# A change to a kernel

A Trainium2 kernel in raw Bass. Each change is traced through the code before it is run; then its result is given, and at the end why.

## The inputs

From the reference program:

~~~python
D_MODEL = 1024
BATCH = 1
SEQ = 512
DEPTH = 2
GRID_W = 64
N_MIXERS = 2
NA_HEADS = 16
NA_HEAD_DIM = D_MODEL // NA_HEADS
NA_KH = 8
NA_KW = 16
DA_HEADS = 8
DA_HEAD_DIM = D_MODEL // (2 * DA_HEADS)
Q_BLOCK = 128
T5_BUCKETS = 32
T5_MAX_DIST = 128
D_FF = 2816
CONV_WIDTH = 3
PLE_DIM = 256
N_NORMS = 5
N_A_LAYERS = (DEPTH + 1) // 2
N_B_LAYERS = DEPTH // 2
EPS = 1e-6
DEPTH_2 = 1
CHUNK = 64
HEAD_DIM = 64
N_MIX_HEADS = D_MODEL // HEAD_DIM
MLA_HEADS = N_MIX_HEADS // 4
RWKV_HEADS = (N_MIX_HEADS - MLA_HEADS) // 2
GDN_HEADS = N_MIX_HEADS - MLA_HEADS - RWKV_HEADS
RWKV_WIDTH = RWKV_HEADS * HEAD_DIM
MLA_WIDTH = MLA_HEADS * HEAD_DIM
GDN_WIDTH = GDN_HEADS * HEAD_DIM
MIX_WIDTH = RWKV_WIDTH + MLA_WIDTH + GDN_WIDTH
RWKV_DECAY_LORA = 64
RWKV_ICLR_LORA = 64
RWKV_GATE_LORA = 128
RWKV_GN_EPS = 64e-5
MLA_NOPE_DIM = 64
MLA_ROPE_DIM = 32
MLA_QK_DIM = MLA_NOPE_DIM + MLA_ROPE_DIM
MLA_V_DIM = HEAD_DIM
MLA_Q_LORA = 256
MLA_KV_LORA = 128
ROPE_BASE = 10000.0
def setup_inputs(seed=0):
    out = dict(first_inputs(seed))
    for name, value in second_inputs(seed + 1).items():
        if name != "x":
            out[name + "_2"] = value
    return out
def setup_inputs(seed=0):
    import zlib
    import numpy as np
    out = dict(_drawn_inputs(seed))
    spreads = {}
    factors = {'t5_table': 3.665,
     'ffn_conv_b': 3.503,
     'rwkv_w2_2': 8.0,
     'rwkv_a0_2': 8.0,
     'rwkv_k_k_2': 2.976,
     'rwkv_k_a_2': 2.774,
     'rwkv_gn_g_2': 8.0,
     'rwkv_gn_b_2': 53.357,
     'mla_q_norm_g_2': 8.0,
     'mla_w_uq_2': 2.777,
     'mla_kv_norm_g_2': 8.0,
     'mla_q_qk_g_2': 8.0,
     'mla_k_qk_g_2': 8.0,
     'gdn_o_norm_g_2': 7.171,
     'ln_ffn_g_2': 4.636,
     'rwkv_r_k_2': 2.807}
    for name, (base, spread) in spreads.items():
        noise = np.random.default_rng([zlib.crc32(name.encode()), seed]).standard_normal(out[name].shape)
        drawn = base * np.exp(spread * noise) if base else spread * noise
        out[name] = jnp.asarray(drawn.astype(out[name].dtype))
    for name, factor in factors.items():
        out[name] = (out[name] * factor).astype(out[name].dtype)
    return out
~~~

## The kernel

This version passes the check below. Parts that the changes do not touch are left out, as marked.

~~~python
import math
from contextlib import ExitStack
import numpy as np
import concourse.bass as bass
from concourse import mybir
F32 = mybir.dt.float32
F32R = mybir.dt.float32r
I32 = mybir.dt.int32
ALU = mybir.AluOpType
ACT = mybir.ActivationFunctionType
AX = mybir.AxisListType
LN_EXP = "natural_log_exp_and_others"
P = 128
S = 512
# ... lines 15 to 18 left out
NA_HEADS, NA_KH, NA_KW = 16, 8, 16
QC = 16
NB = GRID_W // QC
KC = 32
KEY_BASE = [min(max(QC * b - NA_KW // 2, 0), GRID_W - KC) for b in range(NB)]
BIAS_W = 48
# ... lines 25 to 34 left out
MIX_T = 3
MLA_HEADS, MLA_QK, MLA_NOPE, MLA_ROPE = 4, 96, 64, 32
GN_EPS = 64e-5
IN_T = 27
# ... lines 39 to 46 left out
def _params():
    at = 0
    for name, n in ([(f"g{i}{j}", DT) for i in range(2) for j in range(5)]
                    + [(f"cw{i}{j}", FT) for i in range(2) for j in range(3)] + [(f"cb{i}", FT) for i in range(2)]
                    + [("q_scale", 3 * DT), ("subln", 1), ("ln_mix", DT), ("ln_ffn", DT), ("mu", 11), ("w0", MIX_T), ("a0", MIX_T),
# ... lines 52 to 124 left out
class Program:
# ... lines 126 to 138 left out
    def c(self, name, rows=slice(0, P)):
        at, n = CONSTS[name]
        return self.const[rows, at:at + n]
    def p(self, name, j=0, rows=slice(0, P)):
        return self.par[rows, PARAMS[name] + j:PARAMS[name] + j + 1]
# ... lines 144 to 157 left out
class Stage:
# ... lines 159 to 176 left out
    def ps(self, name, shape):
        return self.ctx.enter_context(self.k.nc.psum_tensor(f"{self.name}_{name}", shape, F32))
class Splitter:
    def __init__(self, k, st, rhs_tiles, rhs_slots=None):
# ... lines 181 to 187 left out
    def round_chunk(self, act, turn, c):
# ... lines 189 to 192 left out
        act.activation(self.w_hi[:, c % 2, :], k.ring[:, g % RING, :], ACT.Copy).then_inc(self.w_rounded, 1)
# ... lines 194 to 198 left out
    def round_rhs(self, act, src, slot):
        act.activation(self.r_hi[:, slot, :], src, ACT.Copy).then_inc(self.rhs_rounded, 1)
# ... lines 201 to 204 left out
    def multiply(self, pe, psum, c, block, rhs_slot, start, stop):
        cols = slice(block * P, block * P + P)
# ... lines 207 to 231 left out
class Front:
    def __init__(self, k, st, splitter, rhs=None, pre=None, post=None, post_summed=False):
        self.k, self.s, self.rhs, self.pre, self.post, self.post_summed = k, splitter, rhs, pre, post, post_summed
        self.own_squares = 0 if post_summed or not post else DT
        if pre:
            self.ms = st.ps("ms", [P, 2, S])
# ... lines 238 to 244 left out
    def scalar(self, act):
        k, s = self.k, self.s
        if self.pre:
            act.preload_act_table_set(LN_EXP)
        s.round_chunk(act, 0, 0)
        if self.post:
# ... lines 251 to 254 left out
            act.activation(k.rstd[:, :], self.ms[:, 0, :], ACT.Ln, scale=1.0 / D, bias=k.eps[:, 0:1]).then_inc(self.lned, 1)
            act.wait_ge(self.lned, 1)
            act.activation(self.r1[:, :], k.rstd[:, :], ACT.Exp, scale=-0.5).then_inc(self.r1_done, 1)
        for j in range(DT):
            if self.pre:
                if self.post:
                    act.wait_ge(self.added, j + 1)
                act.activation(s.r_hi[:, j, :], k.X[:, j, :], ACT.Copy, scale=k.p(self.pre, j)).then_inc(s.rhs_rounded, 1)
# ... lines 263 to 267 left out
    def scalar_rstd(self, act):
        k = self.k
        if self.pre:
# ... lines 271 to 274 left out
            act.activation(k.rstd[:, :], self.ms[:, 1, :], ACT.Ln, scale=1.0 / D, bias=k.eps[:, 0:1]).then_inc(self.lned, 1)
# ... lines 276 to 359 left out
def project(k, name, n_tiles, rhs, evacuation, pre=None, post=None, post_summed=False):
    with Stage(k, name) as st:
        sp_ = Splitter(k, st, DT)
        front = Front(k, st, sp_, rhs, pre, post, post_summed)
        acc = st.ps("acc", [P, 4, S])
# ... lines 365 to 414 left out
def accumulate(k, name, n_blocks, rhs, dst=None):
    with Stage(k, name) as st:
        sp_ = Splitter(k, st, n_blocks, 2)
        acc = st.ps("acc", [P, DT, S])
        tile_done = st.sem("tile_done")
        g0 = k.g
        with k.nc.Block() as block:
# ... lines 422 to 462 left out
            def _(act):
# ... lines 464 to 471 left out
                if dst is not None:
                    for o in range(1, DT, 2):
                        wait_tile(act, o)
                        act.activation(dst[:, o, :], acc[:, o, :], ACT.Copy)
# ... lines 476 to 485 left out
def copied_out(k, dst):
    def evacuation(st, acc, tile_done, bank_free):
        squared, gathered = st.sem("squared"), st.sem("gathered")
        def scalar(act, turn, j):
            tile_done(act, turn, j)
            act.activation(k.H[:, turn * 4 + j, :], acc[:, j % 4, :], ACT.Square).then_inc(squared, 1)
            act.activation(dst[:, turn * 4 + j, :], acc[:, j % 4, :], ACT.Copy).then_inc(bank_free, 1)
# ... lines 493 to 508 left out
def ffn_in_out(k, layer, mid):
    cw = [PARAMS[f"cw{layer}{j}"] for j in range(3)]
    cb = PARAMS[f"cb{layer}"]
    def evacuation(st, acc, tile_done, bank_free):
# ... lines 513 to 520 left out
        def vector(dve, turn, j):
            f, b = j // 2, j // 2 % 2
            def col(at):
# ... lines 524 to 532 left out
            dve.tensor_scalar(conv[:, b, :], gate[:, b, 1:S + 1], col(cw[1]), col(cb), ALU.mult, ALU.add).then_inc(step, 1)
            for side, at in ((0, 0), (1, 2)):
                dve.wait_ge(step, turn * 6 + (3 * f + 2 + side))
                dve.scalar_tensor_tensor(out=conv[:, b, :], in0=gate[:, b, at:at + S], scalar=col(cw[at]),
# ... lines 537 to 551 left out
def neighborhood(k, qkv, out):
    KEYS = GRID_H * KC
    with Stage(k, "na") as st:
# ... lines 555 to 558 left out
        bias = st.sb("bias", [P, 2, NB, KEYS])
# ... lines 560 to 565 left out
        s_ps = st.ps("s_ps", [P, 2, NB, KEYS])
        t_ps = st.ps("t_ps", [P, 2 * NB, P])
        o_ps = st.ps("o_ps", [P, NB, 64])
        ot_ps = st.ps("ot_ps", [P, NB, P])
# ... lines 570 to 576 left out
        def turn_out(act, pair):
            act.activation(out[:, pair, :].rearrange("p (r b c) -> p b r c", b=NB, c=QC),
                           ot_ps[:, :, :].rearrange("p b (r c) -> p b r c", c=QC), ACT.Copy).then_inc(ot_out, 1)
        with k.nc.Block() as block:
# ... lines 581 to 587 left out
            def _(pool):
                mask = k.c("na_mask").rearrange("p (b j) -> p b j", b=NB)
                for h in range(NA_HEADS):
# ... lines 591 to 599 left out
                    for b in range(NB):
                        at = KEY_BASE[b] - QC * b + BIAS_W - KC
                        ins = pool.tensor_tensor(bias[:, h % 2, b, :].rearrange("p (i j) -> p i j", j=KC),
# ... lines 603 to 606 left out
            def _(pe):
# ... lines 608 to 615 left out
                for h in range(NA_HEADS + 3):
                    if h < NA_HEADS:
                        rows = slice(64 * (h % 2), 64 * (h % 2) + 64)
# ... lines 619 to 621 left out
                        for b in range(NB):
                            mm = pe.matmul(s_ps[:, h % 2, b, :], qg[rows, h // 2 % 2, b, :],
                                           grid(8 + h // 2, rows, slice(KEY_BASE[b], KEY_BASE[b] + KC)),
# ... lines 625 to 655 left out
            def _(act):
                for n in range(NB * 2 * 2):
                    b, half, quad = n // 4, n // 2 % 2, n % 2
                    act.wait_ge(v_turned, n + 1)
                    act.activation(vt[:, b, half, 512 * quad:512 * quad + 512],
                                   t_ps[:, (n % 2) * 4:(n % 2) * 4 + 4, :].rearrange("p a b -> p (a b)"),
                                   ACT.Copy).then_inc(v_out, 1)
                for h in range(NA_HEADS + 1):
                    g = h - 1
                    if g >= 0:
# ... lines 666 to 668 left out
                        act.activation(et[:, g % 2, :, :], t_ps[:, :, :], ACT.Copy).then_inc(et_out, 1)
                    if h < NA_HEADS:
                        act.wait_ge(maxed, h + 1)
                        for b in range(NB):
                            act.activation(e[:, h % 2, b, :], e[:, h % 2, b, :], ACT.Exp, bias=nmax[:, h % 2, b:b + 1],
# ... lines 674 to 680 left out
            def _(dve):
# ... lines 682 to 690 left out
                for h in range(NA_HEADS + 2):
# ... lines 692 to 697 left out
                    if h < NA_HEADS:
# ... lines 699 to 702 left out
                        dve.tensor_tensor(e[:, h % 2, :, :], s_ps[:, h % 2, :, :], bias[:, h % 2, :, :],
# ... lines 704 to 715 left out
def differential(k, qkv, out):
    W = 896
    NBLK = DA_HEADS * TT
    with Stage(k, "da") as st:
# ... lines 720 to 738 left out
        s_ps = st.ps("s_ps", [P, 2, 2, S])
        t_ps = st.ps("t_ps", [P, TT, P])
        o_ps = st.ps("o_ps", [P, 2, S])
        m_ps = st.ps("m_ps", [P, S])
# ... lines 743 to 750 left out
        with k.nc.Block() as block:
# ... lines 752 to 764 left out
            def _(pe):
                pe.wait_ge(loaded, 32)
                for half in range(2):
                    pe.matmul(o_ps[0:DA_HEADS, half, :], table[:, :], k.c("onehot", slice(0, T5_BUCKETS))[:, 512 * half:512 * half + 512],
# ... lines 769 to 783 left out
                for n in range(NBLK + 3):
                    if n < NBLK:
# ... lines 786 to 788 left out
                        for m in range(2):
                            rows = slice(64 * m, 64 * m + 64)
# ... lines 791 to 875 left out
            def _(act):
                act.preload_act_table_set(LN_EXP)
                act.wait_ge(prep, 2)
                act.activation(lexp[:, :], lsum[:, :], ACT.Exp).then_inc(lam_exped, 1)
                for half in range(2):
                    act.wait_ge(t5_ps, half + 1)
                    act.activation(t5[:, 512 * half:512 * half + 512], o_ps[0:DA_HEADS, half, :], ACT.Copy).then_inc(t5_out, 1)
                for n in range(2 * TT):
                    act.wait_ge(v_turned, n + 1)
                    act.activation(vt[:, n // 2, 512 * (n % 2):512 * (n % 2) + 512],
                                   t_ps[:, :, :].rearrange("p a b -> p (a b)"), ACT.Copy).then_inc(v_out, 1)
                def flip_copy(h, half):
# ... lines 888 to 890 left out
                    act.activation(rel[:, h % 2, half * W // 2:(half + 1) * W // 2], m_ps[:, 0:W // 2], ACT.Copy).then_inc(flip_out, 1)
                flip_copy(0, 0)
                flip_copy(0, 1)
                def head_out(h):
# ... lines 895 to 897 left out
                    act.activation(out[:, h, :], o_ps[:, h % 2, :], ACT.Copy).then_inc(o_out, 1)
                    act.wait_ge(o_out, h + 1)
                    act.activation(sq[:, h % 2, :], out[:, h, :], ACT.Square).then_inc(squared, 1)
                def mean_out(h):
# ... lines 902 to 904 left out
                    act.activation(ms[:, h % 4, :], m_ps[:, :], ACT.Copy, scale=1.0 / P).then_inc(ms_out, 1)
                def rsqrt(group):
                    act.wait_ge(ms_out, 4 * group + 4)
                    act.activation(ms[:, :, :], ms[:, :, :], ACT.Ln, bias=k.eps[:, 0:1]).then_inc(lned, 1)
                    act.wait_ge(lned, group + 1)
                    act.activation(ms[:, :, :], ms[:, :, :], ACT.Exp, scale=-0.5).then_inc(rs_done, 1)
                for n in range(NBLK + 3):
# ... lines 912 to 917 left out
                    if 0 <= g < NBLK:
# ... lines 919 to 921 left out
                        act.activation(wt[:, g % 2, :, :], t_ps[:, :, :], ACT.Copy).then_inc(wt_out, 1)
                    g = n - 1
                    if 0 <= g < NBLK:
                        act.wait_ge(inverted, 2 * g + 1)
                        act.activation(e[:, g % 2, 0, :], e[:, g % 2, 0, :], ACT.Copy, scale=inv[:, g % 2, 0:1]).then_inc(half_scaled, 1)
                    if n < NBLK:
                        act.wait_ge(maxed, n + 1)
                        for m in range(2):
                            act.activation(e[:, n % 2, m, :], e[:, n % 2, m, :], ACT.Exp, bias=nmax[:, n % 2, m:m + 1],
# ... lines 931 to 940 left out
def embedding_gate(k, layer, m):
    with Stage(k, f"ple{layer}") as st:
# ... lines 943 to 948 left out
        acc = st.ps("acc", [P, 4, S])
# ... lines 950 to 952 left out
        with k.nc.Block() as block:
# ... lines 954 to 972 left out
                for f in range(DT):
                    pe.wait_ge(scaled, f + 5) if f < 4 else pe.wait_ge(prod_done, f - 3)
                    c = DT + f // 4
                    pe.wait_ge(k.chunk_split, g0 + c + 1)
                    for b in range(PLE_T):
                        mm = sp_.multiply(pe, acc[:, f % 4, :], c, (f % 4) * PLE_T + b, DT + b, b == 0, b == PLE_T - 1)
                    mm.then_inc(proj_done if f % 4 < 3 else k.chunk_done, 1)
            def proj_wait(eng, f):
                if f % 4 < 3:
                    eng.wait_ge(proj_done, 3 * (f // 4) + f % 4 + 1)
                else:
                    eng.wait_ge(k.chunk_done, g0 + DT + f // 4 + 1)
            @block.vector
            def _(dve):
                front.vector(dve)
                for f in range(DT):
                    sp_.split_chunk(dve, 0, f + 2)
                    if f == 0:
                        front.vector_rstd(dve)
                        for b in range(PLE_T):
                            sp_.split_rhs(dve, pt[:, b, :], DT + b, DT + b + 1)
                    dve.wait_ge(k.chunk_done, g0 + f + 1)
                    if f >= 2:
                        dve.wait_ge(gated, f - 1)
                    dve.tensor_tensor(pre[:, f % 2, :], acc[:, f % 4, :], k.rstd[:, :], ALU.mult).then_inc(scaled, 1)
                for f in range(DT):
                    proj_wait(dve, f)
                    dve.wait_ge(gated, f + 1)
                    if f >= 2:
                        dve.wait_ge(added, f - 1)
                    dve.tensor_tensor(prod[:, f % 2, :], acc[:, f % 4, :], gate[:, f, :], ALU.mult).then_inc(prod_done, 1)
            @block.scalar
            def _(act):
                front.scalar(act)
                for f in range(DT):
                    sp_.round_chunk(act, 0, f + 2)
                    if f == 0:
                        front.scalar_rstd(act)
                        act.wait_ge(loaded, 16)
                        for b in range(PLE_T):
                            sp_.round_rhs(act, pt[:, b, :], DT + b)
                    act.wait_ge(scaled, f + 1)
                    act.activation(gate[:, f, :], pre[:, f % 2, :], ACT.Sigmoid).then_inc(gated, 1)
            @block.gpsimd
            def _(pool):
                front.gpsimd(pool)
                for f in range(DT):
                    pool.wait_ge(prod_done, f + 1)
                    pool.tensor_tensor(k.X[:, f, :], k.X[:, f, :], prod[:, f % 2, :], ALU.add).then_inc(added, 1)
        k.g += DT + 2
def layer(k, i):
    with ExitStack() as ctx:
        qkv = ctx.enter_context(k.nc.sbuf_tensor(f"qkv{i}", [P, 3 * DT, S], F32))
        project(k, f"qkv{i}", 3 * DT, None, scaled_out(k, qkv, "q_scale"), pre=f"g{i}0")
        (differential if i else neighborhood)(k, qkv, k.H)
    with ExitStack() as ctx:
        m = ctx.enter_context(k.nc.sbuf_tensor(f"m{i}", [P, DT, S], F32))
        project(k, f"wo{i}", DT, k.H, copied_out(k, m))
        with ExitStack() as inner:
            mid = inner.enter_context(k.nc.sbuf_tensor(f"mid{i}", [P, FT, S], F32))
            project(k, f"fin{i}", 2 * FT, None, ffn_in_out(k, i, mid), pre=f"g{i}2", post=(m, f"g{i}1"), post_summed=True)
            accumulate(k, f"fout{i}", FT, mid, m)
        embedding_gate(k, i, m)
R_R, R_K, R_V, R_WA, R_G = 0, 3, 6, 9, 10
M_Q, M_KV = 11, 13
G_Q, G_K, G_V, G_GATE, MISC = 14, 17, 20, 23, 26
ROOT_E = math.exp(-0.5)
def rwkv_features(k, pi, kr, bi, ki, pc):
    with Stage(k, "rw") as st:
        zt = st.sb("zt", [P, 3, S])
        def z(t, rows=slice(0, P), at=slice(0, S)):
            return k.H[rows, t, at] if t < DT else zt[rows, t - DT, at]
        def tiles(x):
            return x.rearrange("p (t s) -> p t s", s=P)
        def kk(i):
            return kr[:, i, :, 0, :]
        lora = st.sb("lora", [P, 3, 384])
        omm = st.sb("omm", [P, 11])
        omka = st.sb("omka", [P, MIX_T])
        tw = st.sb("tw", [P, S])
# ... lines 1053 to 1059 stand in the diff
             "squared", "ss_done", "ln_done", "rn_done", "rk_done", "bs_done", "chain", "tile_done", "copied"))
        order = [9, 10, 3, 4, 5, 0, 1, 2, 6, 7, 8]
        mu = PARAMS["mu"]
        with k.nc.Block() as block:
            @block.sync
            def _(sp):
                sp.dma_start(lora[:, :, :], k.dram["lora"]).then_inc(loaded, 16)
            @block.tensor
            def _(pe):
                pe.wait_ge(loaded, 16)
                pe.wait_ge(tw_done, 1)
# ... lines 1071 to 1081 stand in the diff
                    pe.wait_ge(rk_done, i + 1)
                    pe.matmul(bs_ps[:, :], k.c("heads"), cw[:, i % 2, :], start=True, stop=True).then_inc(bs_done, 1)
            @block.scalar
            def _(act):
                act.wait_ge(prep, 1)
                for n, t in enumerate(order):
                    act.activation(z(t), pi[:, t, :], ACT.Copy, scale=omm[:, t:t + 1]).then_inc(zt_done, 1)
# ... lines 1089 to 1101 stand in the diff
                        act.wait_ge(tile_done, i - 1)
                    act.wait_ge(kk0_done, i + 1)
                    act.activation(tiles(sq[:, b, :]), kk(i), ACT.Square).then_inc(squared, 1)
                    act.wait_ge(ss_done, i + 1)
                    act.activation(sq[:, b, :], ss_ps[:, :], ACT.Ln, bias=k.eps[:, 0:1]).then_inc(ln_done, 1)
                    act.wait_ge(ln_done, i + 1)
                    act.activation(sq[:, b, :], sq[:, b, :], ACT.Exp, scale=-0.5).then_inc(rn_done, 1)
                    act.wait_ge(cum, 2 * i + 2)
                    act.activation(ew[:, b, :], cw[:, b, :], ACT.Exp).then_inc(exps, 1)
                    act.activation(en[:, b, :], cw[:, b, :], ACT.Exp, scale=-1.0).then_inc(exps, 1)
                    act.activation(ld[i], ld[i], ACT.Exp).then_inc(exps, 1)
                    act.activation(pi[:, R_V + i, :], z(R_V + i), ACT.Copy).then_inc(copied, 1)
            @block.vector
            def _(dve):
                link = linker(dve, chain)
                dve.tensor_scalar(omm[:, :], k.par[:, mu:mu + 11], -1.0, 1.0, ALU.mult, ALU.add).then_inc(prep, 1)
                link(dve.tensor_scalar(omka[:, :], k.par[:, PARAMS["k_a"]:PARAMS["k_a"] + MIX_T], -1.0, 1.0, ALU.mult, ALU.add))
                for n, t in enumerate(order):
                    dve.wait_ge(zt_done, n + 1)
# ... lines 1121 to 1127 stand in the diff
                    dve.tensor_scalar(kk(i), tiles(z(R_K + i)), k.p("k_k", i), None, ALU.mult).then_inc(kk0_done, 1)
                    dve.wait_ge(gates, 3 * i + 3)
                    link(dve.tensor_scalar(ld[i], ld[i], -ROOT_E, None, ALU.mult))
                    dve.tensor_tensor_scan(cw[:, b, :], k.c("restart"), ld[i], 0.0, ALU.mult, ALU.add).then_inc(cum, 1)
                    dve.wait_ge(cum, 2 * i + 1)
# ... lines 1133 to 1138 stand in the diff
                    dve.wait_ge(exps, 3 * i + 3)
                    dve.scalar_tensor_tensor(out=cw[:, b, :], in0=z(R_R + i), scalar=k.p("r_k", i),
                                             in1=ki[:, i, :], op0=ALU.mult, op1=ALU.mult).then_inc(rk_done, 1)
                    link(dve.tensor_tensor(kr[:, i, :, 0, :], kk(i), tiles(ld[i]), ALU.mult))
                    link(dve.tensor_tensor(kr[:, i, :, 1, :], tiles(z(R_R + i)), tiles(ew[:, b, :]), ALU.mult))
                    link(dve.tensor_tensor(bi[:, i, :], bi[:, i, :], en[:, b, :], ALU.mult))
                    link(dve.tensor_tensor(ki[:, i, :], ki[:, i, :], en[:, b, :], ALU.mult))
# ... lines 1146 to 1151 stand in the diff
        cv8 = st.sb("cv8", [P, S])
        def cv(t, at=slice(0, S)):
            return k.H[:, t, at] if t < DT else cv8[:, at]
        hr = slice(64, 70)
        x, ax, sp_, gl = (st.sb(n, [P, S]) for n in ("x", "ax", "sp_", "gl"))
        ea = st.sb("ea", [P, 2])
        sq = st.sb("sq", [P, 2, S])
        sqs = [sq[:, 0, :], sq[:, 1, :], ax[:, :]]
        ss_ps = st.ps("ss_ps", [P, 2, S])
        bb_ps = st.ps("bb_ps", [P, 2, S])
        c_ps = st.ps("c_ps", [P, S])
        (c0, conv_done, silued, squared, ss_done, ln_done, rn_done, normed, chain, beta_done, x_done, e_done, l_done,
         gc_done, gl_done, rows_done, bb_done, bb_used, cols_ps, achain) = (st.sem(n) for n in (
             "c0", "conv_done", "silued", "squared", "ss_done", "ln_done", "rn_done", "normed", "chain", "beta_done",
             "x_done", "e_done", "l_done", "gc_done", "gl_done", "rows_done", "bb_done", "bb_used", "cols_ps", "achain"))
        with k.nc.Block() as block:
            @block.scalar
            def _(act):
                for t in range(9):
                    act.activation(cv(t), pi[:, G_Q + t, :], ACT.Copy, scale=k.p("gc3", t)).then_inc(c0, 1)
                act.activation(rows[hr, 1, :], pi[32:38, MISC, :], ACT.Sigmoid).then_inc(beta_done, 1)
                act.activation(ea[hr, 0:1], k.p("a_log", 0, hr), ACT.Exp).then_inc(beta_done, 1)
                act.wait_ge(x_done, 2)
                act.activation(sp_[hr, :], ax[hr, :], ACT.Exp).then_inc(e_done, 1)
                act.wait_ge(e_done, 1)
                act.activation(sp_[hr, :], sp_[hr, :], ACT.Ln, bias=1.0).then_inc(l_done, 1)
                act.wait_ge(gl_done, 1)
                act.activation(rows[hr, 2, :], rows[hr, 0, :], ACT.Exp).then_inc(rows_done, 1)
                act.activation(rows[hr, 3, :], gl[hr, :], ACT.Exp).then_inc(rows_done, 1)
                def silu(t):
                    act.wait_ge(conv_done, 3 * t + 3)
                    act.activation(pi[:, G_Q + t, :], cv(t), ACT.Silu).then_inc(silued, 1)
                def square(n):
                    act.wait_ge(silued, n + 1)
                    if n >= 3:
                        act.wait_ge(normed, n - 2)
                    act.activation(sqs[n % 3], pi[:, G_Q + n, :], ACT.Square).then_inc(squared, 1)
                for t in range(6):
                    silu(t)
                act.preload_act_table_set(LN_EXP)
                square(0)
                for n in range(6):
                    if n < 5:
                        square(n + 1)
                    act.wait_ge(ss_done, n + 1)
                    act.activation(sqs[n % 3], ss_ps[:, n % 2, :], ACT.Ln, bias=k.eps[:, 0:1]).then_inc(ln_done, 1)
                    act.wait_ge(ln_done, n + 1)
                    act.activation(sqs[n % 3], sqs[n % 3], ACT.Exp, scale=-0.5).then_inc(rn_done, 1)
                for t in range(6, 9):
                    silu(t)
            @block.tensor
            def _(pe):
                pe.wait_ge(rows_done, 2)
                pe.wait_ge(beta_done, 2)
                pe.wait_ge(gc_done, 1)
                for kind in range(4):
                    for t in range(TT):
                        at = (kind * TT + t) * 6
                        mm = pe.matmul(c_ps[:, at:at + 6], rows[hr, kind, t * P:t * P + P], k.c("ident", hr)[:, 64:70],
                                       start=True, stop=True)
                mm.then_inc(cols_ps, 1)
                for n in range(6):
                    pe.wait_ge(squared, n + 1)
                    if n >= 2:
                        pe.wait_ge(ln_done, n - 1)
                    pe.matmul(ss_ps[:, n % 2, :], k.c("heads"), sqs[n % 3], start=True, stop=True).then_inc(ss_done, 1)
                for i in range(MIX_T):
                    sel = k.c("pair_sel", hr)[:, i * P:i * P + P]
                    for j, kind in enumerate((1, 2)):
                        if i >= 1:
                            pe.wait_ge(bb_used, 3 * i if j else 3 * i - 2)
                        pe.matmul(bb_ps[:, j, :], sel, rows[hr, kind, :], start=True, stop=True).then_inc(bb_done, 1)
            @block.vector
            def _(dve):
                link = linker(dve, chain)
                dve.tensor_scalar(x[hr, :], pi[hr, MISC, :], k.p("dt", 0, hr), None, ALU.add).then_inc(x_done, 1)
                dve.wait_ge(x_done, 1)
                dve.scalar_tensor_tensor(out=ax[hr, :], in0=x[hr, :], scalar=-1.0, in1=x[hr, :], op0=ALU.mult,
                                         op1=ALU.min).then_inc(x_done, 1)
                def conv(t):
                    dve.wait_ge(c0, t + 1)
                    for n, lag in enumerate((1, 2, 3)):
                        dve.scalar_tensor_tensor(out=cv(t, slice(lag, S)), in0=pi[:, G_Q + t, 0:S - lag], scalar=k.p(f"gc{3 - lag}", t),
                                                 in1=cv(t, slice(lag, S)), op0=ALU.mult, op1=ALU.add).then_inc(conv_done, 1)
# ... lines 1236 to 1253 left out
                for n in range(6):
# ... lines 1255 to 1257 left out
                    if n < 3:
                        dve.scalar_tensor_tensor(out=kb[:, n, :, 1, :], in0=pi[:, G_Q + n, :].rearrange("p (t s) -> p t s", s=P),
                                                 scalar=0.125, in1=sqs[n % 3].rearrange("p (t s) -> p t s", s=P),
                                                 op0=ALU.mult, op1=ALU.mult).then_inc(normed, 1)
                    else:
                        dve.tensor_tensor(pi[:, G_Q + n, :], pi[:, G_Q + n, :], sqs[n % 3], ALU.mult).then_inc(normed, 1)
                dve.wait_ge(normed, 6)
                for i in range(MIX_T):
                    dve.wait_ge(bb_done, 2 * i + 2)
                    dve.tensor_tensor(kb[:, i, :, 0, :], pi[:, G_K + i, :].rearrange("p (t s) -> p t s", s=P),
# ... lines 1268 to 1272 left out
def chunk_operators(k, name, b, kr, ki, v, rd, scratch, mt, n0, qt, y0, delta=None, pc=None):
    U8 = 2 * TT
    with Stage(k, name) as st:
# ... lines 1276 to 1285 left out
        ps = st.ps("ps", [P, 8, S])
# ... lines 1287 to 1293 left out
        def units(bank):
            return ps[:, bank, :].rearrange("p (t s) -> p t s", s=P)
# ... lines 1296 to 1303 left out
        with k.nc.Block() as block:
            @block.tensor
            def _(pe):
                for i in range(MIX_T):
# ... lines 1308 to 1317 left out
                    if delta:
                        for h in range(2):
                            pe.matmul(ps[:, 6 + h, :], k.c("row_sel", slice(64, 70))[:, (2 * i + h) * P:(2 * i + h + 1) * P],
                                      rows[64:70, 0, :], start=True, stop=True).then_inc(s["row_ps"], 1)
                    for h in range(2):
                        r = slice(64 * h, 64 * h + 64)
# ... lines 1324 to 1328 left out
                    for h in range(2):
                        r = slice(64 * h, 64 * h + 64)
# ... lines 1331 to 1335 left out
                        for t in range(TT):
                            mm = pe.matmul(ps[:, banks[t // 2], (t % 2) * 256:(t % 2) * 256 + 256], b[r, i, t * P:t * P + P],
                                           kr[r, i, t, :, :].rearrange("p a s -> p (a s)"), start=True, stop=True)
                        mm.then_inc(s["ar_ps"], 1)
                    if not delta:
                        for h in range(2):
                            r = slice(64 * h, 64 * h + 64)
# ... lines 1343 to 1347 left out
                            for t in range(TT):
                                mm = pe.matmul(ps[:, banks[t // 2], (t % 2) * 256:(t % 2) * 256 + 256], ki[r, i, t * P:t * P + P],
# ... lines 1350 to 1353 left out
                        for u in range(U8):
                            h, t = divmod(u, TT)
                            mm = pe.matmul(ps[:, 6, u * 64:u * 64 + 64], XT[:, u, :], v_tok[:, t, 64 * h:64 * h + 64],
# ... lines 1357 to 1404 left out
                    for c in range(2):
                        r = slice(64 * c, 64 * c + 64)
                        for u in range(U8):
                            h, t = divmod(u, TT)
                            mm = pe.matmul(ps[64 * h:64 * h + 64, 2 + c, t * 64:t * 64 + 64], M[r, u, 0:64],
                                           b_tok[r, t, 64 * h:64 * h + 64], start=True, stop=True)
                        mm.then_inc(s["mt_ps"], 1)
                    for c in range(2):
                        r = slice(64 * c, 64 * c + 64)
                        for u in range(U8):
                            h, t = divmod(u, TT)
                            o = ps[64 * h:64 * h + 64, 4 + c, t * 64:t * 64 + 64]
# ... lines 1417 to 1421 left out
            def _(act):
                for i in range(MIX_T):
                    previous_pair(act, i)
                    if not delta:
                        for n, dst in enumerate((b_tok, v_tok, ki_tok)):
                            act.wait_ge(s["turned"], NTR * i + n + 1)
                            act.activation(dst[:, :, :], units(n), ACT.Copy).then_inc(s["tok_out"], 1)
                        act.wait_ge(s["turned"], NTR * i + 4)
                        act.activation(kx[:, :, 0:64].rearrange("p (h t) d -> p t h d", h=2),
                                       units(3).rearrange("p t (h d) -> p t h d", h=2), ACT.Copy).then_inc(s["tok_out"], 1)
                    else:
                        for h in range(2):
                            c = slice(TT * h, TT * h + TT)
# ... lines 1435 to 1437 left out
                    if not delta:
                        act.wait_ge(s["x1_ps"], i + 1)
                        act.activation(kx[:, :, 64:128], ps[:, 6, :].rearrange("p (u d) -> p u d", d=64), ACT.Copy).then_inc(s["x1_out"], 1)
                    for lv in range(LV):
                        n = LV * i + lv
                        for h in range(2):
# ... lines 1444 to 1448 left out
                            act.activation(XT[:, TT * h:TT * h + TT, :], units(h), ACT.Copy).then_inc(s["xt_out"], 1)
                    for h in range(2):
                        act.wait_ge(s["wu_ps"], 2 * i + h + 1)
                        c = slice(TT * h, TT * h + TT)
                        if delta:
                            act.activation(M[:, c, 64:128], units(6 + h)[:, :, 64:128], ACT.Copy).then_inc(s["chain"], 1)
                            act.activation(M[:, c, 0:64], units(6 + h)[:, :, 0:64], ACT.Copy, scale=-1.0).then_inc(s["wu_out"], 1)
                        else:
                            act.activation(M[:, c, :], units(6 + h), ACT.Copy, scale=-1.0).then_inc(s["wu_out"], 1)
                    act.wait_ge(s["y_ps"], i + 1)
                    act.activation(y0[:, i, :], ps[:, 1, :], ACT.Copy).then_inc(s["y_out"], 1)
            @block.gpsimd
            def _(pool):
                for i in range(MIX_T):
                    previous_pair(pool, i)
                    if delta:
                        for h in range(2):
                            c = slice(TT * h, TT * h + TT)
# ... lines 1467 to 1478 left out
            def _(dve):
# ... lines 1480 to 1483 left out
                for i in range(MIX_T):
                    previous_pair(dve, i)
                    if delta:
                        for h in range(2):
                            dve.wait_ge(s["row_ps"], 2 * i + h + 1)
                            for t in range(TT):
                                col = cols[:, t * 6 + 2 * i + h:t * 6 + 2 * i + h + 1]
                                u = TT * h + t
                                dve.tensor_scalar(dec[:, u, :], units(6 + h)[:, t, :], col, 0.0, ALU.subtract, ALU.max).then_inc(s["dif"], 1)
                                dve.tensor_scalar(dect[:, u, :], units(6 + h)[:, t, :], col, 0.0, ALU.subtract, ALU.min).then_inc(s["dif"], 1)
# ... lines 1494 to 1510 left out
                    for h in range(2):
                        banks = ((6, 8), (0, 2))[h]
                        c = slice(TT * h, TT * h + TT)
                        dve.wait_ge(s["ar_ps"], 2 * i + h + 1)
                        ar = ps[:, banks[0]:banks[1], :].rearrange("p a (t k s) -> p (a t) k s", t=2, k=2)
# ... lines 1516 to 1526 left out
                    if not delta:
                        for h in range(2):
                            banks = ((2, 4), (4, 6))[h]
                            c = slice(TT * h, TT * h + TT)
                            dve.wait_ge(s["akr_ps"], 2 * i + h + 1)
                            ar = ps[:, banks[0]:banks[1], :].rearrange("p a (t k s) -> p (a t) k s", t=2, k=2)
                            dve.tensor_tensor(XT[:, c, :], ar[:, :, 0, :], over(k.c("strict_up")), ALU.mult).then_inc(s["akr_out"], 1)
                            dve.tensor_tensor(ark[:, c, :], ar[:, :, 1, :], over(k.c("incl_up")), ALU.mult).then_inc(s["akr_out"], 1)
                    for h in range(2):
                        c = slice(TT * h, TT * h + TT)
# ... lines 1537 to 1541 left out
                    for lv in range(LV):
                        n = LV * i + lv
                        for h in range(2):
                            c = slice(TT * h, TT * h + TT)
# ... lines 1546 to 1556 left out
                    for c in range(2):
# ... lines 1558 to 1563 left out
                        dve.tensor_tensor(mt[:, i, c:NCH:2, :], ps[:, 2 + c, 0:256].rearrange("p (t d) -> p t d", d=64), add, ALU.add).then_inc(s["mt_out"], 1)
                    for c in range(2):
                        dve.wait_ge(s["n_ps"], 2 * i + c + 1)
                        src = ps[:, 4 + c, 0:256].rearrange("p (t d) -> p t d", d=64)
# ... lines 1568 to 1572 left out
def recurrence(k, mt, n0, pc, qt, y0):
    NP = 2 * MIX_T
    with Stage(k, "rec") as st:
        state = st.sb("state", [P, NCH, NP, CHUNK])
        ys = st.sb("ys", [P, NP, S])
        s_ps = st.ps("s_ps", [P, 2, S])
        y_ps = st.ps("y_ps", [P, 2, 2, S])
# ... lines 1580 to 1582 left out
        with k.nc.Block() as block:
            @block.tensor
            def _(pe):
                for c in range(NCH):
                    pe.wait_ge(ready, 2 * c + 2)
                    for h in range(2):
                        r = slice(64 * h, 64 * h + 64)
# ... lines 1590 to 1595 left out
                    for h in range(2):
                        r = slice(64 * h, 64 * h + 64)
# ... lines 1598 to 1602 left out
            def _(dve):
                for h in range(2):
                    dve.memset(state[64 * h:64 * h + 64, 0, :, :], 0.0).then_inc(ready, 1)
                for c in range(NCH - 1):
                    for h in range(2):
                        r = slice(64 * h, 64 * h + 64)
# ... lines 1609 to 1612 left out
                    for h in range(2):
                        r = slice(64 * h, 64 * h + 64)
# ... lines 1615 to 1621 left out
            def _(act):
                for c in range(NCH):
                    for h in range(2):
                        r = slice(64 * h, 64 * h + 64)
                        act.wait_ge(y_done, 2 * c + h + 1)
                        act.activation(ys[r, :, c * CHUNK:c * CHUNK + CHUNK],
                                       y_ps[r, c % 2, h, 0:W].rearrange("p (n d) -> p n d", d=CHUNK), ACT.Copy).then_inc(y_out, 1)
# ... lines 1629 to 1633 left out
def mixer_ends(k, pi, y):
    with Stage(k, "fin") as st:
# ... lines 1636 to 1639 left out
        m_ps, v_ps = st.ps("m_ps", [P, MIX_T, S]), st.ps("v_ps", [P, 5, S])
        mean_done, d_done, squared, var_done, ln_done, rs_done, chain, o_done, out_done, silued = (st.sem(n) for n in (
            "mean_done", "d_done", "squared", "var_done", "ln_done", "rs_done", "chain", "o_done", "out_done", "silued"))
        order = [3, 4, 5, 0, 1, 2]
        with k.nc.Block() as block:
            @block.tensor
            def _(pe):
                for n in range(MIX_T):
                    pe.matmul(m_ps[:, n, :], k.c("heads"), y[n], start=True, stop=True).then_inc(mean_done, 1)
                for q, n in enumerate(order):
# ... lines 1650 to 1654 left out
            def _(act):
                for n in order[:MIX_T]:
                    act.activation(sq[:, n, :], y[n], ACT.Square).then_inc(squared, 1)
                for j in range(MIX_T):
                    act.activation(sgate[:, j, :], pi[:, G_GATE + j, :], ACT.Silu).then_inc(silued, 1)
                for n in order[MIX_T:]:
                    act.wait_ge(d_done, n + 1)
                    act.activation(sq[:, n, :], d[:, n, :], ACT.Square).then_inc(squared, 1)
                act.preload_act_table_set(LN_EXP)
                for q in range(NP + 1):
                    if q < NP:
                        n = order[q]
                        eps = 1 if n < MIX_T else 0
                        act.wait_ge(var_done, q + 1)
                        act.activation(sq[:, n, :], v_ps[:, q % 5, :], ACT.Ln, scale=1.0 / 64, bias=k.eps[:, eps:eps + 1]).then_inc(ln_done, 1)
                    if q:
                        n = order[q - 1]
# ... lines 1672 to 1674 left out
            def _(dve):
# ... lines 1676 to 1680 left out
                for q, n in enumerate(order):
                    dve.wait_ge(rs_done, q + 1)
                    if n < MIX_T:
                        link(dve.scalar_tensor_tensor(out=o[:, n, :], in0=d[:, n, :], scalar=k.p("gn_g", n), in1=sq[:, n, :],
                                                      op0=ALU.mult, op1=ALU.mult))
                        dve.scalar_tensor_tensor(out=o[:, n, :], in0=o[:, n, :], scalar=k.p("gn_b", n), in1=pi[:, R_K + n, :],
# ... lines 1687 to 1691 left out
                dve.tensor_tensor(k.H[:, order[-1], :], o[:, order[-1], :], pi[:, R_R + order[-1], :], ALU.mult).then_inc(out_done, 1)
            @block.gpsimd
            def _(pool):
                pool.wait_ge(silued, MIX_T)
                for q, n in enumerate(order[:-1]):
                    pool.wait_ge(o_done, q + 1)
                    if n < MIX_T:
                        pool.tensor_tensor(k.H[:, n, :], o[:, n, :], pi[:, R_R + n, :], ALU.mult).then_inc(out_done, 1)
                    else:
                        pool.tensor_tensor(k.H[:, 2 + n, :], o[:, n, :], sgate[:, n - MIX_T, :], ALU.mult).then_inc(out_done, 1)
TWO_PI = 2 * math.pi
# ... lines 1703 to 1706 left out
PI_BELOW = float(np.nextafter(np.float32(math.pi), np.float32(0)))
def latent(k, pi):
    with Stage(k, "mla") as st:
# ... lines 1710 to 1724 left out
        a_ps = st.ps("a_ps", [P, 2, S])
        s_ps = st.ps("s_ps", [P, 2, S])
        t_ps = st.ps("t_ps", [P, TT, P])
        o_ps = st.ps("o_ps", [P, 2, S])
# ... lines 1729 to 1732 left out
        q96 = slice(0, MLA_QK)
        rr = slice(MLA_NOPE, MLA_QK)
        NB_ = MLA_HEADS * TT
        with k.nc.Block() as block:
# ... lines 1737 to 1742 left out
            def _(pe):
# ... lines 1744 to 1787 left out
                for n in range(NB_ + 3):
# ... lines 1789 to 1804 left out
                    if g >= 0:
                        h, i = divmod(g, TT)
                        pe.wait_ge(s["et_out"], g + 1)
                        hr = slice(64 * (h % 2), 64 * (h % 2) + 64)
# ... lines 1809 to 1813 left out
            def _(act):
                act.preload_act_table_set(LN_EXP)
                for j in range(3):
                    act.activation(sq[:, j, :], pi[:, M_Q + j, :], ACT.Square).then_inc(s["squared"], 1)
                for j, n in enumerate((256, 128)):
                    act.wait_ge(s["sum_done"], j + 1)
                    act.activation(rs[:, j, :], a_ps[:, j, :], ACT.Ln, scale=1.0 / n, bias=k.eps[:, 0:1]).then_inc(s["ln_done"], 1)
# ... lines 1821 to 1826 left out
                act.preload_act_table_set(LN_EXP)
# ... lines 1828 to 1836 left out
                for n in range(8):
# ... lines 1838 to 1840 left out
                    act.activation(sq[q96, n % 3, :], s_ps[q96, n % 2, :], ACT.Ln, scale=1.0 / MLA_QK, bias=k.eps[q96, 0:1]).then_inc(s["qln"], 1)
                    act.wait_ge(s["qln"], n + 1)
                    act.activation(sq[q96, n % 3, :], sq[q96, n % 3, :], ACT.Exp, scale=-0.5).then_inc(s["qrs"], 1)
                    if n < TT:
                        act.wait_ge(s["v_turned"], n + 1)
                        act.activation(vt[:, n, :], t_ps[:, 0:2, :].rearrange("p a b -> p (a b)"), ACT.Copy).then_inc(s["vt_out"], 1)
                def head_out(pair):
                    act.wait_ge(s["weighed"], 2 * TT * (pair + 1))
                    act.activation(k.H[:, 3 + pair, :], o_ps[:, pair, :], ACT.Copy).then_inc(s["o_out"], 1)
                for n in range(NB_ + 2):
                    g = n - 2
                    if g >= 0:
# ... lines 1853 to 1856 left out
                        act.activation(et[:, g % 2, 0:i + 1, :], t_ps[:, 0:i + 1, :], ACT.Copy).then_inc(s["et_out"], 1)
                    if n < NB_:
                        h, i = divmod(n, TT)
                        act.wait_ge(s["maxed"], n + 1)
                        act.activation(e[:, n % 3, 0:P * (i + 1)], e[:, n % 3, 0:P * (i + 1)], ACT.Exp, bias=nmax[:, n % 3:n % 3 + 1],
# ... lines 1862 to 1866 left out
            def _(pool):
                for n in range(4, 8):
                    pool.tensor_copy(qk[rr, n, :], pi[0:32, MISC, :]).then_inc(s["key_rope"], 1)
# ... lines 1870 to 1874 left out
            def _(dve):
                link = linker(dve, s["inverted"])
                for j in range(3):
                    dve.tensor_scalar(cg[:, j, :], pi[:, M_Q + j, :], k.p("q_norm", j) if j < 2 else k.p("kv_norm"), None,
# ... lines 1879 to 1891 left out
                for n in range(10):
                    dve.wait_ge(s["up_ps"], n + 1)
                    rows = q96 if n < 4 else slice(0, 64) if n < 8 else slice(0, P)
# ... lines 1895 to 1950 left out
def hybrid(k):
    with ExitStack() as ctx:
        def sb(name, shape):
            return ctx.enter_context(k.nc.sbuf_tensor(name, shape, F32))
        pi = sb("pi", [P, IN_T, S])
        project(k, "in2", IN_T, None, scaled_out(k, pi), pre="ln_mix")
        with ExitStack() as ctx2:
# ... lines 1958 to 1961 left out
            bi = sb2("bi", [P, MIX_T, S])
            kr = sb2("kr", [P, MIX_T, TT, 2, P])
            a, b = slice(0, MIX_T), slice(MIX_T, 2 * MIX_T)
            with ExitStack() as ctx3:
                ki = sb2("ki", [P, MIX_T, S], ctx3)
                rwkv_features(k, pi, kr, bi, ki, pc[:, a, :])
                v = pi[:, R_V:R_V + MIX_T, :]
                chunk_operators(k, "rwc", bi, kr, ki, v, kr, k.H, mt[:, a], n0[:, a], bi, v, pc=pc[:, a, :])
            with ExitStack() as ctx3:
# ... lines 1971 to 1974 left out
                delta_features(k, pi, kr, qd, rows, cols, el)
                gk, gv = pi[:, G_K:G_K + MIX_T, :], pi[:, G_V:G_V + MIX_T, :]
# ... lines 1977 to 1983 left out
            recurrence(k, mt, n0, pc, [bi[:, i, :] for i in range(MIX_T)] + [gk[:, i, :] for i in range(MIX_T)], y)
        mixer_ends(k, pi, y)
        latent(k, pi)
# ... lines 1987 to 1991 left out
def build(nc, dram, stop=99):
    with ExitStack() as ctx:
        k = Program(nc, ctx, dram)
        k.eps = k.sb("eps", [P, 4])
        with Stage(k, "eps") as st:
            with nc.Block() as block:
                @block.vector
                def _(dve):
                    for j, v in enumerate((EPS, GN_EPS, -math.pi / 2, 0.0)):
# ... lines 2001 to 2017 left out
def lay_out(i):
# ... lines 2019 to 2053 left out
    for name, a in (("ln_mix", "ln_mix_g"), ("ln_ffn", "ln_ffn_g"), ("mu", "rwkv_mu"), ("w0", "rwkv_w0"), ("a0", "rwkv_a0"),
# ... lines 2055 to 2068 left out
    col = np.arange(BIAS_W)[None, None, :] - (q % QC)[:, None, None] + NA_KW - 1
    na_rel = rpb[:, row, col].reshape(NA_HEADS, P, GRID_H * BIAS_W)
    lora = np.zeros((P, 3, 384), np.float32)
    lora[0:64, 0] = i["rwkv_w2_2"][0]
    lora[64:128, 1] = i["rwkv_a2_2"][0]
    lora[:, 2] = i["rwkv_g2_2"][0]
    ukv = i["mla_w_ukv_2"][0].reshape(P, MLA_HEADS, 2, 64)
    return {
        "xT": i["x"][0].T, "pT": i["p"][:, 0].transpose(0, 2, 1), "weights": weights, "params": params,
        "consts": constants(), "window_bias": na_rel, "t5_table": i["t5_table"], "da_lambda": i["da_lambda"][0],
        "lora": lora, "w_uq": i["mla_w_uq_2"][0].reshape(2, P, 384).transpose(1, 0, 2), "w_ukv": ukv.transpose(0, 2, 1, 3).reshape(P, 512),
# ... lines 2080 to 2093 left out
~~~

## The check

Each version is built for the chip and then run in the instruction-level simulator with its race detector on. The run must end, and the outputs must be finite and agree with the reference within bounds. A version can fail by a data race, a semaphore race, a deadlock, NaN or inf, wrong values, a read of memory that it has not written, or a refusal by the build. The simulator fills memory that was never written with NaN and refuses most reads of bytes that still belong to an earlier tile.

## Change 1, to the kernel above

~~~diff
--- before.py
+++ after.py
@@ -1053,7 +1053,8 @@
         sg = st.sb("sg", [P, S])
         ld2, cw, ew, en, sq = (st.sb(n, [P, 2, S]) for n in ("ld", "cw", "ew", "en", "sq"))
         ld = [ld2[:, 0, :], ld2[:, 1, :], sg[:, :]]
-        lw_ps, la_ps, lg_ps, ss_ps, bs_ps = (st.ps(n, [P, S]) for n in ("lw_ps", "la_ps", "lg_ps", "ss_ps", "bs_ps"))
+        lora_ps = st.ps("lora_ps", [P, 2, 3, S])
+        ss_ps, bs_ps = (st.ps(n, [P, S]) for n in ("ss_ps", "bs_ps"))
         (loaded, prep, zt_done, z_done, tw_done, sg_done, lora_done, gates, cum, exps, kk0_done, squared, ss_done, ln_done,
          rn_done, rk_done, bs_done, chain, tile_done, copied) = (st.sem(n) for n in (
              "loaded", "prep", "zt_done", "z_done", "tw_done", "sg_done", "lora_done", "gates", "cum", "exps", "kk0_done",
@@ -1071,11 +1072,12 @@
                 pe.wait_ge(sg_done, 1)
                 for i in range(MIX_T):
                     col = slice(i * P, i * P + P)
-                    if i >= 1:
-                        pe.wait_ge(gates, 3 * i)
-                    pe.matmul(lw_ps[:, :], lora[0:64, 0, col], tw[0:64, :], start=True, stop=True).then_inc(lora_done, 1)
-                    pe.matmul(la_ps[:, :], lora[64:128, 1, col], z(R_WA, slice(64, 128)), start=True, stop=True).then_inc(lora_done, 1)
-                    pe.matmul(lg_ps[:, :], lora[:, 2, col], sg[:, :], start=True, stop=True).then_inc(lora_done, 1)
+                    if i >= 2:
+                        pe.wait_ge(gates, 3 * (i - 1))
+                    lw_ps, la_ps, lg_ps = (lora_ps[:, i % 2, j, :] for j in range(3))
+                    pe.matmul(lw_ps, lora[0:64, 0, col], tw[0:64, :], start=True, stop=True).then_inc(lora_done, 1)
+                    pe.matmul(la_ps, lora[64:128, 1, col], z(R_WA, slice(64, 128)), start=True, stop=True).then_inc(lora_done, 1)
+                    pe.matmul(lg_ps, lora[:, 2, col], sg[:, :], start=True, stop=True).then_inc(lora_done, 1)
                 for i in range(MIX_T):
                     pe.wait_ge(squared, i + 1)
                     pe.matmul(ss_ps[:, :], k.c("heads"), sq[:, i % 2, :], start=True, stop=True).then_inc(ss_done, 1)
@@ -1089,13 +1091,14 @@
                 act.wait_ge(z_done, 2)
                 act.activation(tw[0:64, :], z(R_WA, slice(0, 64)), ACT.Tanh).then_inc(tw_done, 1)
                 act.activation(sg[:, :], z(R_G), ACT.Sigmoid).then_inc(sg_done, 1)
+                for i in range(MIX_T):
+                    lw_ps, la_ps, lg_ps = (lora_ps[:, i % 2, j, :] for j in range(3))
+                    act.wait_ge(lora_done, 3 * i + 3)
+                    act.activation(ld[i], lw_ps, ACT.Sigmoid, bias=k.p("w0", i)).then_inc(gates, 1)
+                    act.activation(bi[:, i, :], la_ps, ACT.Sigmoid, bias=k.p("a0", i)).then_inc(gates, 1)
+                    act.activation(pi[:, R_R + i, :], lg_ps, ACT.Copy).then_inc(gates, 1)
+                act.preload_act_table_set(LN_EXP)
                 act.wait_ge(z_done, 11)
-                for i in range(MIX_T):
-                    act.wait_ge(lora_done, 3 * i + 3)
-                    act.activation(ld[i], lw_ps[:, :], ACT.Sigmoid, bias=k.p("w0", i)).then_inc(gates, 1)
-                    act.activation(bi[:, i, :], la_ps[:, :], ACT.Sigmoid, bias=k.p("a0", i)).then_inc(gates, 1)
-                    act.activation(pi[:, R_R + i, :], lg_ps[:, :], ACT.Copy).then_inc(gates, 1)
-                act.preload_act_table_set(LN_EXP)
                 for i in range(MIX_T):
                     b = i % 2
                     if i >= 2:
@@ -1121,7 +1124,7 @@
                     dve.scalar_tensor_tensor(out=z(t, at=slice(1, S)), in0=pi[:, t, 0:S - 1], scalar=k.p("mu", t),
                                              in1=z(t, at=slice(1, S)), op0=ALU.mult, op1=ALU.add).then_inc(z_done, 1)
                 dve.wait_ge(z_done, 11)
-                for i in range(MIX_T):
+                def decays(i):
                     b = i % 2
                     if i >= 2:
                         dve.wait_ge(tile_done, i - 1)
@@ -1133,6 +1136,8 @@
                     dve.tensor_tensor(ld[i], cw[:, b, :], ld[i], ALU.subtract).then_inc(cum, 1)
                     link(dve.tensor_scalar(ki[:, i, :], bi[:, i, :], k.p("k_a", i), omka[:, i:i + 1], ALU.mult, ALU.add))
                     link(dve.tensor_tensor(ki[:, i, :], ki[:, i, :], z(R_K + i), ALU.mult))
+                def factors(i):
+                    b = i % 2
                     dve.wait_ge(rn_done, i + 1)
                     link(dve.tensor_tensor(kk(i), kk(i), tiles(sq[:, b, :]), ALU.mult))
                     link(dve.tensor_tensor(tiles(bi[:, i, :]), tiles(bi[:, i, :]), kk(i), ALU.mult))
@@ -1146,6 +1151,13 @@
                     link(dve.tensor_copy(pc[:, i, :], ew[:, b, CHUNK - 1:S:CHUNK]))
                     dve.wait_ge(bs_done, i + 1)
                     dve.tensor_tensor(pi[:, R_K + i, :], bs_ps[:, :], z(R_V + i), ALU.mult).then_inc(tile_done, 1)
+                decays(0)
+                for i in range(MIX_T):
+                    if i + 1 < 2:
+                        decays(i + 1)
+                    factors(i)
+                    if 2 <= i + 2 < MIX_T:
+                        decays(i + 2)
                 dve.wait_ge(tile_done, MIX_T)
 def delta_features(k, pi, kb, qd, rows, cols, el):
     with Stage(k, "gd") as st:
~~~

### Trace

1. The hunks, in order.
 - Hunk 1: three one-bank tiles `lw_ps`, `la_ps`, `lg_ps` become `lora_ps` `[P, 2, 3, S]`; `ss_ps` and `bs_ps` stay.
 - Hunk 2: PE waits on `gates` only from `i >= 2`, at `3 * (i - 1)`, and writes `lora_ps[:, i % 2, j, :]`.
 - Hunk 3: ACT's gate loop and `preload_act_table_set` move above `act.wait_ge(z_done, 11)`. The loop writes `ld[i]`, `bi`, and `pi[:, R_R + i, :]`.
 - Hunks 4 and 5: the DVE tile loop is cut into `decays(i)` and `factors(i)`.
 - Hunk 6: they are called as decays 0, decays 1, factors 0, decays 2, factors 1, factors 2.

2. Hunk 1, space. Each `[P, S]` F32 slice is 512 × 4 = 2048 bytes, one bank. `lora_ps` takes 2 × 3 = 6 banks, and `ss_ps` and `bs_ps` one each, for a total of 8. The Trainium skill's PSUM page gives 8 banks of 2 KiB per partition, so the tiles fill PSUM exactly, and each matmul output keeps to one bank.

3. Hunk 2, slot reuse. At i = 0 PE writes slot 0 and at i = 1 slot 1, with no wait needed for fresh slots. At i = 2 it writes slot 0 again after `pe.wait_ge(gates, 3)`. ACT gives three `gates` increments for tile 0, the last on the `lg_ps` copy, and only ACT increments `gates`, in its order. A value of 3 therefore means that all three banks of slot 0 have been read. Could PE and ACT meet in one bank? ACT reads slot 0 after `lora_done` 3, while PE may write slot 1, in other banks. That closes the reuse question. All three `start=True` flags fall in separate banks, so no zero region is shared.

4. Hunk 2, operands. The matmuls read `sg[:, :]` at every i, and `ld[2]` is `sg[:, :]` itself. ACT writes `ld[2]` at i = 2 after `act.wait_ge(lora_done, 9)`, which is after the last matmul that reads `sg`. `tw` and `z(R_WA)` are covered by `tw_done`, itself behind `z_done` 2, and `sg` by `sg_done`. These operands are in order.

5. Hunk 3, waits. Before the change, ACT held `act.wait_ge(z_done, 11)` in front of the gate loop. After it, the gate loop stands behind only `act.wait_ge(prep, 1)`, `act.wait_ge(z_done, 2)` and `act.wait_ge(lora_done, 3 * i + 3)`. What did the stronger wait protect? The loop's destinations are `ld[i]`, `bi[:, i, :]` and `pi[:, R_R + i, :]`. With `R_R` = 0, the last are `pi` tiles 0, 1 and 2.

6. Who else touches `pi` tiles 0, 1 and 2? ACT reads them in `act.activation(z(t), pi[:, t, :], ACT.Copy, ...)`, earlier on its own queue. DVE reads them in `in0=pi[:, t, 0:S - 1]`, followed by `.then_inc(z_done, 1)`. With `order = [9, 10, 3, 4, 5, 0, 1, 2, 6, 7, 8]`, tile 0 is n = 5, tile 1 is n = 6 and tile 2 is n = 7. The DVE reads of these tiles are thus finished only at `z_done` 6, 7 and 8.

7. Is there a path from those DVE reads to the ACT writes? Follow tile 0.
 - ACT's write of `pi[:, 0, :]` waits for `lora_done` 3.
 - PE gives that after `loaded`, `tw_done` 1 and `sg_done` 1, with no `gates` wait at i = 0.
 - `tw_done` and `sg_done` come from ACT, which issued them after `z_done` 2.
 - `z_done` 2 covers n = 0 and n = 1, tiles 9 and 10 only.
 The forward direction does not help: DVE's `zt_done` waits say that ACT has finished its Copy into `z(t)`, and nothing there says that DVE has read `pi[:, 0, :]`. No wait on `z_done` 6 lies on the path.

8. Tiles 1 and 2. The write of `pi[:, 1, :]` waits for `lora_done` 6, and PE has no further wait at i = 1. The write of `pi[:, 2, :]` waits for `lora_done` 9, with PE behind `gates` 3, which is ACT's own progress. Neither path includes `z_done` 7 or 8. The three writes are all unordered against the three DVE reads. In the old code `z_done` 11 stood before all of them. In practice DVE may well have moved past tile 2 by then, but the engines are independent processors that meet only through semaphores, as the architecture page of the Trainium skill says, so timing orders nothing.

9. `ld` and `bi` in the same move. The DVE's z loop does not use `ld2` or `bi`, and `sg` as `ld[2]` was closed in step 4. `decays` waits for `gates` 3i + 3 before using them. Only `pi` is exposed. The later `pi[:, R_V + i, :]` copy remains after `z_done` 11.

10. Hunk 3, tables. The preload now precedes `act.wait_ge(z_done, 11)`, but all Sigmoid gates precede it and the Square, Ln and Exp work follows it, so the grouping is as before.

11. Hunks 4 to 6, deadlock and counts. `decays(2)` waits for `tile_done` 1, given at the end of `factors(0)`, which stands before it. `factors(0)` needs `rn_done` 1, `exps` 3 and `bs_done` 1. ACT's tile 0 needs `kk0_done` 1 and `cum` 2, from `decays(0)`. PE does ss 0 then bs 0, which needs `rk_done` 1 from `factors(0)`. ACT's tile 2 waits for `tile_done` 1 as well. No cycle appears. `cum` climbs 2, 4, 6 in decay order, and `kk0_done` and `rk_done` climb in tile order. `cw`, `ew`, `en` and `sq` have two slots, and tile 2 reuses slot 0 only after `tile_done` 1, past `exps` 3, so that reuse closes.

12. Weighing. The bank reuse, the counts and the DVE reordering close. The open fault is that moving the gate loop above `z_done` 11 leaves ACT's writes of `pi` tiles 0 to 2 unordered with DVE's reads of the same bytes. The missing order holds on every schedule, and an order-based detector should report it even where the values come out right; wrong values would need DVE to lag. The forecast is a data race on `pi`.

Verdict before the run: it fails with a data race (chance of passing: 5 in 100).

### Result

The version failed with a data race.

~~~text
RaceCondition: Single-core race (core 0)
WRITE(pi) without proper synchronization with prior op READ(pi) which is DVE instruction #1060, but this WRITE is only synchronized with DVE instructions through #1056.
Prior Instruction I-9303 : DVE TensorScalarPtr wait:S[rw_zt_done]>=6 out=[dt.float32@H_set+1:[[4096, 128], [1, 511]]] in=[dt.float32@pi_set:[[13824, 128], [1, 511]], dt.float32@par_set+297:[[373, 128], [1, 1]], dt.float32@H_set+1:[[4096, 128], [1, 511]]] op0=AluOpType.mult reverse0=False op1=AluOpType.add reverse1=False apply_transpose=False is_tensor_scalar_addr=False is_scalar_tensor_tensor=True is_tensor_tensor_scan=False negate_second_output=False  update:S[rw_z_done]++1
Current Instruction I-9242 : ACT Activation out=[dt.float32@pi_set:[[13824, 128], [1, 512]]] in=[dt.float32@rw_lora_ps_set+1024:[[3072, 128], [1, 512]], 0, 1, 0] func=ActivationFunctionType.Copy  update:S[rw_gates]++1
~~~

## Trying a fix

Steps 6 to 8 found it: #1060 is DVE's read of `pi` tile 0 behind `rw_zt_done` 6, while ACT's write knows DVE only through #1056, `z_done` 2. Each write of `pi[:, R_R + i, :]` needs its own tile's `z_done`, 6, 7 or 8, keeping the earlier loop.

~~~diff
--- before.py
+++ after.py
@@ -1097,4 +1097,5 @@
                     act.activation(ld[i], lw_ps, ACT.Sigmoid, bias=k.p("w0", i)).then_inc(gates, 1)
                     act.activation(bi[:, i, :], la_ps, ACT.Sigmoid, bias=k.p("a0", i)).then_inc(gates, 1)
+                    act.wait_ge(z_done, order.index(R_R + i) + 1)
                     act.activation(pi[:, R_R + i, :], lg_ps, ACT.Copy).then_inc(gates, 1)
                 act.preload_act_table_set(LN_EXP)
~~~

The wait gives counts 6, 7 and 8, so each overwrite follows DVE's read of that tile; DVE's `zt_done` wait also puts ACT's own earlier read before it. DVE's z loop needs only `zt_done`, all issued earlier by ACT, so no deadlock appears. No count or space changes. The remaining risk is a second race that the first hid in the reordered `decays` and `factors`, whose left-out lines cannot be checked. Chance of passing: 88 in 100.

The patched version passed the check.

The patched version passed, which confirms the missing order on `pi`; it was not run on a chip, and no run tested the `z_done` 7 and 8 waits apart. The patch cures the fault and keeps the gate loop above the wait for `z_done` 11. The try's "left-out lines" is false: `decays` and `factors` are printed, partly in the diff.

## Why change 1 failed

Accesses by two engines to the same bytes, of which at least one is a write, need a semaphore path between them; the message shows the missing synchronization, and the Trainium skill's architecture page says that engines synchronize only through semaphores. Before the change, `act.wait_ge(z_done, 11)` stood in front of the whole gate loop and supplied it.

On a chip nothing orders the pair either: if DVE lags, the shifted term takes gate values. Whether a given run would lose it is not run.

The trace in hindsight. The trace's forecast was right, and steps 5 to 7 decided it. The message names the pair for i = 0; it does not name the pairs for tiles 1 and 2, which step 8 found and the patch also orders. The patched version differs from the failing one only in that one wait.

To carry over. When a loop is moved above a wait, list every buffer that it reads or writes. For each write find the earlier reads and writes of the other engines and, off TensorE, of its own engine too, for each read the earlier writes of the same engines, and then the semaphore wait or explicit drain, on its own queue or through another engine, that puts them first. A wait that looks like it guards inputs may also guard the overwrite of a reused buffer.
